# A change to a kernel

A Trainium2 kernel in Tile for eight cores. Each change is traced through the code before it is run; then its result is given, and at the end why.

## The inputs

From the reference program:

~~~python
D_MODEL = 1024
BATCH = 1
SEQ = 512
DEPTH = 2
N_MIXERS = 2
EPS = 1e-6
BLOCK = 128
RET_HEADS = D_MODEL // 256
RET_DK = 256
RET_DV = 2 * RET_DK
RET_QK = RET_HEADS * RET_DK
RET_V = RET_HEADS * RET_DV
RET_IN = 2 * RET_QK + 2 * RET_V
ROPE_BASE = 10000.0
SB_HEADS = D_MODEL // 64
SB_DH = 64
SB_IN = 3 * SB_HEADS * SB_DH
D_FF = 2816
CONV_W = 3
kernel_name = "hybrid_retention_stickbreaking_convffn"
_drawn_inputs = setup_float32
def setup_float32(seed: int = 0) -> dict:
    key = jax.random.key(0)
    ks = jax.random.split(key, 16)
    n_ret = (DEPTH + 1) // 2
    n_sb = DEPTH // 2
    nrm = lambda k, shape, fan_in: jax.random.normal(k, shape, jnp.float32) * fan_in ** -0.5
    gain = lambda k, shape: 1.0 + 0.02 * jax.random.normal(k, shape, jnp.float32)
    return {
        "x": jax.random.normal(ks[0], (BATCH, SEQ, D_MODEL), jnp.float32),
        "ret_norm": gain(ks[1], (n_ret, D_MODEL)),
        "ret_w_in": nrm(ks[2], (n_ret, D_MODEL, RET_IN), D_MODEL),
        "ret_w_out": nrm(ks[3], (n_ret, RET_V, D_MODEL), RET_V),
        "sb_norm": gain(ks[4], (n_sb, D_MODEL)),
        "sb_w_in": nrm(ks[5], (n_sb, D_MODEL, SB_IN), D_MODEL),
        "sb_w_out": nrm(ks[6], (n_sb, SB_HEADS * SB_DH, D_MODEL), SB_HEADS * SB_DH),
        "ffn_norm": gain(ks[7], (DEPTH, D_MODEL)),
        "ffn_w_up": nrm(ks[8], (DEPTH, D_MODEL, 2 * D_FF), D_MODEL),
        "ffn_conv_w": nrm(ks[9], (DEPTH, CONV_W, 2 * D_FF), CONV_W),
        "ffn_conv_b": 0.02 * jax.random.normal(ks[10], (DEPTH, 2 * D_FF), jnp.float32),
        "ffn_w_down": nrm(ks[11], (DEPTH, D_FF, D_MODEL), D_FF),
        "final_norm": gain(ks[12], (D_MODEL,)),
    }
def setup_float32(seed=0):
    import zlib
    import numpy as np
    out = dict(_drawn_inputs(seed))
    spreads = {}
    factors = {'sb_norm': 5.093, 'ffn_norm': 3.006, 'ffn_conv_b': 3.062, 'final_norm': 2.89}
    for name, (base, spread) in spreads.items():
        noise = np.random.default_rng([zlib.crc32(name.encode()), seed]).standard_normal(out[name].shape)
        drawn = base * np.exp(spread * noise) if base else spread * noise
        out[name] = __import__('jax').numpy.asarray(drawn.astype(out[name].dtype))
    for name, factor in factors.items():
        out[name] = (out[name] * factor).astype(out[name].dtype)
    return out
def setup_inputs():
    return {k: jnp.asarray(v).astype(jnp.bfloat16) for k, v in setup_float32(0).items()}
~~~

## The kernel

This version passes the check below.

~~~python
import ml_dtypes
import numpy as np
import concourse.bass as bass
from concourse import mybir
A = mybir.ActivationFunctionType
O = mybir.AluOpType
AX = mybir.AxisListType
F32 = mybir.dt.float32
B16 = mybir.dt.bfloat16
RANKS = ("core_a", "core_b", "hbm")
EPS = 1e-6
T = 256
E = 2
FT = (128, 128, 96)
def input_shard_spec():
    return {
        "x": (None, None, RANKS),
        "ret_norm": (None, RANKS),
        "sb_norm": (None, RANKS),
        "ffn_norm": (None, RANKS),
        "final_norm": (RANKS,),
        "ret_w_out": (None, RANKS, None),
        "sb_w_out": (None, RANKS, None),
        "ffn_w_down": (None, RANKS, None),
    }
def _tables():
    i = np.arange(128)
    ident = (i[:, None] == i[None, :]).astype(np.float32)
    after = -(i[:, None] > i[None, :]).astype(np.float32)
    mask = np.where(i[:, None] >= i[None, :], -1e30, 0.0).astype(np.float32)
    mats = np.concatenate([ident, after, -np.ones((128, 128)), mask, np.ones((128, 128))], 1)
    pos = np.arange(512, dtype=np.float64)
    freq = 10000.0 ** (-np.arange(0, 256, 2, dtype=np.float64) / 256)
    ang = freq[:, None] * pos[None, :]
    j = np.arange(512)
    dec = []
    for h in range(4):
        lg = np.log(1.0 - 2.0 ** (-5.0 - h))
        d = j[None, :] - i[:, None]
        dec.append(np.where(d >= 0, np.exp(np.maximum(d, 0) * lg) / 16.0, 0.0))
    b = lambda a: np.ascontiguousarray(a).astype(ml_dtypes.bfloat16)
    trig = np.concatenate([np.cos(ang), np.sin(ang), np.cos(ang)], 1)
    return b(mats), trig.astype(np.float32), np.stack(dec).astype(np.float32)
def kernel(tc, ins, outs):
    nc = tc.nc
    V, S, P, G = nc.vector, nc.scalar, nc.tensor, nc.gpsimd
    mats_d, trig_d, dec_d = _tables()
    mats_d = nc.inline_tensor(mats_d, "k_mats")
    trig_d = nc.inline_tensor(trig_d, "k_trig")
    dec_d = nc.inline_tensor(dec_d, "k_dec")
    with (
        tc.sbuf_pool(name="keep", bufs=1) as keep,
        tc.sbuf_pool(name="work", bufs=2) as work,
        tc.psum_pool(name="pmm", bufs=6) as pmm,
        tc.psum_pool(name="psm", bufs=2) as psm,
    ):
        def kt(shape, dt, name):
            return keep.tile(shape, dt, name=name)
        def wt(shape, dt, name, bufs=None):
            return work.tile(shape, dt, name=name, **({"bufs": bufs} if bufs else {}))
        def bank(name="mm"):
            return pmm.tile([128, 2, T], F32, name=name, tag="mm")
        def small(shape, name, dt=F32):
            return psm.tile(shape, dt, name=name, tag="sm")
        xin = kt([128, 4, 128], B16, "xin")
        mats = kt([128, 5, 128], B16, "mats")
        xsrc = ins["x"][0].rearrange("(b p) f -> p b f", p=128)
        nc.sync.dma_start(out=xin[:, 0:2], in_=xsrc[:, 0:2])
        nc.scalar.dma_start(out=mats[:], in_=mats_d[:, :].rearrange("p (m c) -> p m c", m=5))
        nc.sync.dma_start(out=xin[:, 2:4], in_=xsrc[:, 2:4])
        IDN, AFT, NEG, MSK, ONE = (mats[:, i, :] for i in range(5))
        gains = kt([128, 5], B16, "gains")
        for c, g in enumerate((ins["ret_norm"][0], ins["ffn_norm"][0], ins["sb_norm"][0], ins["ffn_norm"][1], ins["final_norm"][:])):
            nc.scalar.dma_start(out=gains[:, c : c + 1], in_=g.rearrange("(p o) -> p o", o=1))
        gainf = kt([128, 5], F32, "gainf")
        V.tensor_copy(gainf[:], gains[:])
        pid = nc.sync.partition_id()
        head = nc.sync.snap(pid // 2)
        wr = kt([128, 8, 4, 256], B16, "wr")
        rw = ins["ret_w_in"][0].rearrange("(k p) c -> p k c", p=128)
        def sync_after(load, *others):
            for o in others:
                if o is not None:
                    tc.add_manual_dep(
                        load.ins, o.ins.name,
                        mybir.DependencyInfo(mybir.DependencyClass.Sync, mybir.DependencyReason.DATA),
                        reason="keep the DMA queues clear for the exchanges",
                    )
        def load_wr(j, after=None):
            off = (head * 256, 1024 + head * 256, 2048 + pid * 256, 4096 + pid * 256)[j]
            sync_after(nc.sync.dma_start(out=wr[:, :, j, :], in_=rw[:, :, bass.ds(off, 256)]), after)
        trig = kt([128, 3, 512], F32, "trig")
        dec = kt([128, 512], F32, "dec")
        wro = kt([128, 2, 1024], B16, "wro")
        crow = kt([16, 352], B16, "crow")
        conv = kt([128, 3, 16], F32, "conv")
        wup = [kt([128, 8, 2, 352], B16, f"wup{l}") for l in range(2)]
        wdn = [kt([128, 3, 1024], B16, f"wdn{l}") for l in range(2)]
        wsb = kt([128, 8, 3, 128], B16, "wsb")
        wso = kt([128, 1024], B16, "wso")
        def load_ret(after):
            load_wr(2, after)
            sync_after(nc.sync.dma_start(out=trig[:], in_=trig_d[:, :].rearrange("p (m c) -> p m c", m=3)), after)
            load_wr(3)
            nc.sync.dma_start(out=dec[:], in_=dec_d[bass.ds(head, 1), :, :].rearrange("o p c -> p (o c)"))
            nc.sync.dma_start(out=wro[:], in_=ins["ret_w_out"][0].rearrange("(k p) c -> p k c", p=128))
            for l in range(2):
                for gv in range(2):
                    r = (l * 2 + gv) * 4
                    off = gv * 2816 + pid * 352
                    nc.sync.dma_start(out=crow[r : r + 3, :], in_=ins["ffn_conv_w"][l][:, bass.ds(off, 352)])
                    nc.sync.dma_start(out=crow[r + 3 : r + 4, :], in_=ins["ffn_conv_b"][l : l + 1, bass.ds(off, 352)])
        def load_up(l, kk, after):
            src = ins["ffn_w_up"][l].rearrange("(k p) c -> p k c", p=128)
            for gv in range(2):
                d = nc.sync.dma_start(out=wup[l][:, kk, gv, :], in_=src[:, kk, bass.ds(gv * 2816 + pid * 352, 352)])
                sync_after(d, after)
        def load_down(l, after):
            src = ins["ffn_w_down"][l]
            sync_after(nc.sync.dma_start(out=wdn[l][:, 0:2, :], in_=src[0:256, :].rearrange("(k p) c -> p k c", p=128)), after)
            sync_after(nc.sync.dma_start(out=wdn[l][0:96, 2, :], in_=src[256:352, :]), after)
        def load_stick(after):
            src = ins["sb_w_in"][0].rearrange("(k p) c -> p k c", p=128)
            for j in range(3):
                sync_after(nc.sync.dma_start(out=wsb[:, :, j, :], in_=src[:, :, bass.ds(j * 1024 + pid * 128, 128)]), after)
            sync_after(nc.sync.dma_start(out=wso[:], in_=ins["sb_w_out"][0]), after)
        half = kt([128, 2], F32, "nhalf")
        V.memset(half[:], -0.5)
        N_X = 18
        hs = [kt([128, T + E], B16, f"hs{h}") for h in range(2)]
        hr = [kt([128, 8, T + E], B16, f"hr{h}") for h in range(2)]
        as4 = [kt([128, 8, T + E], B16, f"as{h}") for h in range(2)]
        ar4 = [kt([128, 8, T + E], B16, f"ar{h}") for h in range(2)]
        shared = [t[:] for t in hr + ar4]
        xres = kt([128, 512], F32, "xres")
        qT = kt([128, 2, 512], B16, "qT")
        kT = kt([128, 2, 512], B16, "kT")
        vv = kt([128, 4, 256], B16, "vv")
        sqk = kt([128, 2, 2], F32, "sqk")
        steps = kt([128, 2, 2], F32, "steps")
        usb = [kt([128, 6, T + 2], F32, f"usb{h}") for h in range(2)]
        V.memset(usb[0][:, :, 0:2], 0.0)
        qS = kt([128, 512], B16, "qS")
        kS = kt([128, 512], B16, "kS")
        vS = kt([128, 4, 128], B16, "vS")
        with tc.collective(replica_groups=[list(range(8))], shared_outs=shared, sems=N_X) as cc:
            sems = list(cc.sems)
            def gather(dst, src):
                sem = sems.pop()
                inc = cc.remote_dma_broadcast_einops(dst, src, remote_sem=sem, repeat="R p f -> S p R f")
                cc.wait_inc(sem, inc, acquire=[dst])
            def alltoall(dst, src):
                sem = sems.pop()
                inc = cc.remote_dma_broadcast_einops(dst, src, remote_sem=sem, rearrange="R p S f -> S p R f")
                cc.wait_inc(sem, inc, acquire=[dst])
            def norm_scale(s, h):
                x = xres[:, h * T : (h + 1) * T]
                sq = wt([128, T], B16, "sq")
                V.tensor_mul(sq[:], x, x)
                S.activation(hs[h][:, 0:T], x, A.Copy, scale=gainf[:, s : s + 1])
                return sq
            def norm_send(h, sq):
                ps = small([128, 2], "ss")
                for b in range(2):
                    P.matmul(ps[:, b : b + 1], sq[:, b * 128 : (b + 1) * 128], ONE[:, 0:1], start=True, stop=True)
                last = V.tensor_copy(hs[h][:, T : T + 2], ps[:])
                gather(hr[h][:], hs[h][:])
                return last
            def meansq(h):
                st = wt([128, 2], F32, "st")
                V.tensor_reduce(st[:], hr[h][:, :, T : T + 2].rearrange("p r j -> p j r"), AX.X, O.add)
                V.tensor_scalar(st[:], st[:], 1.0 / 1024, EPS, O.mult, O.add)
                return st
            def rsqrt_of(h):
                st = meansq(h)
                rs = wt([128, 2], F32, "rs")
                G.tensor_tensor(rs[:], st[:], half[:], O.pow)
                return rs
            def spread(rs):
                hl = wt([128, 2, 2], B16, "rhl")
                V.tensor_copy(hl[:, 0, :], rs[:])
                V.tensor_sub(hl[:, 1, :], rs[:], hl[:, 0, :])
                ps = small([128, T], "rsp")
                for b in range(2):
                    for i in range(2):
                        P.matmul(ps[:, b * 128 : (b + 1) * 128], hl[:, i, b : b + 1].to_broadcast([128, 128]), IDN, start=i == 0, stop=i == 1)
                out = wt([128, T], F32, "rsb")
                S.copy(out[:], ps[:])
                return out
            def proj(ps, w, src, n=128):
                for k in range(8):
                    P.matmul(ps, w(k), src[:, k, 0:T], start=k == 0, stop=k == 7)
            def add_reduced(ps, h):
                x = xres[:, h * T : (h + 1) * T]
                V.tensor_add(x, ps, x)
            def retention(h):
                src = hr[h]
                t0 = h * T
                def rope(ps, dst):
                    cs, sc_ = trig[:, 0:2, t0 : t0 + T], trig[:, 1:3, t0 : t0 + T]
                    p1 = wt([128, 2, T], F32, "p1")
                    p2 = wt([128, 2, T], F32, "p2")
                    V.tensor_mul(p1[:], ps[:], cs)
                    V.tensor_mul(p2[:], ps[:], sc_)
                    V.tensor_sub(dst[:, 0, t0 : t0 + T], p1[:, 0, :], p1[:, 1, :])
                    V.tensor_add(dst[:, 1, t0 : t0 + T], p2[:, 0, :], p2[:, 1, :])
                bq = bank()
                for m in range(2):
                    proj(bq[:, m, :], lambda k: wr[:, k, 0, m * 128 : (m + 1) * 128], src)
                st = meansq(h)
                rs = wt([128, 2], F32, "rs")
                G.tensor_tensor(rs[:], st[:], half[:], O.pow)
                rope(bq, qT)
                yield "q"
                bk = bank()
                for m in range(2):
                    proj(bk[:, m, :], lambda k: wr[:, k, 1, m * 128 : (m + 1) * 128], src)
                V.tensor_scalar(steps[:, h, :], st[:], EPS, None, O.mult)
                V.tensor_mul(sqk[:, h, :], rs[:], rs[:])
                rsb = spread(rs)
                rope(bk, kT)
                yield "k"
                bv = bank()
                for b in range(2):
                    for k in range(8):
                        P.matmul(bv[:, b, :], src[:, k, b * 128 : (b + 1) * 128], wr[:, k, 2, :], start=k == 0, stop=k == 7)
                S.copy(vv[:, 2 * h : 2 * h + 2, :], bv[:])
                yield "v"
                bg = bank()
                for m in range(2):
                    proj(bg[:, m, :], lambda k: wr[:, k, 3, m * 128 : (m + 1) * 128], src)
                gs = wt([128, 2, T], F32, "gs")
                gf = wt([128, 2, T], F32, "gf")
                V.tensor_mul(gf[:], bg[:], rsb[:].unsqueeze(1).to_broadcast([128, 2, T]))
                S.activation(gs[:], gf[:], A.Silu)
                yield "g"
                nb = 2 * h + 2
                sc = wt([128, 4, T], B16, "sc")
                for sb in range(nb):
                    lo = max(sb * 128 - t0, 0)
                    ps = bank("scp")
                    for m in range(2):
                        P.matmul(ps[:, 0, lo:T], kT[:, m, sb * 128 : (sb + 1) * 128], qT[:, m, t0 + lo : t0 + T], start=m == 0, stop=m == 1)
                    off = t0 + lo - sb * 128
                    V.scalar_tensor_tensor(sc[:, sb, lo:T], ps[:, 0, lo:T], sqk[:, sb // 2, sb % 2 : sb % 2 + 1], dec[:, off : off + T - lo], O.mult, O.mult)
                yield "s"
                bo = bank()
                for m in range(2):
                    for sb in range(nb):
                        lo = max(sb * 128 - t0, 0)
                        P.matmul(bo[:, m, lo:T], vv[:, sb, m * 128 : (m + 1) * 128], sc[:, sb, lo:T], start=sb == 0, stop=sb == nb - 1)
                osq = wt([128, 2, T], B16, "osq")
                S.activation(osq[:], bo[:], A.Square)
                y = wt([128, 2, T], B16, "y")
                V.tensor_mul(y[:], bo[:], gs[:])
                yield "o"
                dst = as4[h]
                for b in range(2):
                    for n in range(2):
                        ps = bank()
                        pf = ps[:].rearrange("p a c -> p (a c)")
                        for m in range(2):
                            P.matmul(pf, y[:, m, b * 128 : (b + 1) * 128], wro[:, m, n * 512 : (n + 1) * 512], start=m == 0, stop=m == 1)
                        o = dst[:, n * 4 : n * 4 + 4, b * 128 : (b + 1) * 128]
                        (S.copy if n else V.tensor_copy)(o, pf.rearrange("p (d c) -> p d c", d=4))
                    if b == 0:
                        pss = small([128, 2], "oss")
                        for c in range(2):
                            for m in range(2):
                                P.matmul(pss[:, c : c + 1], osq[:, m, c * 128 : (c + 1) * 128], ONE[:, 0:1], start=m == 0, stop=m == 1)
                        V.tensor_copy(dst[:, :, T : T + 2], pss[:].unsqueeze(1).to_broadcast([128, 8, 2]))
                alltoall(ar4[h][:], dst[:])
                yield "end"
            def ret_reduce(h):
                rv = ar4[h]
                st = wt([128, 4, 2], F32, "st4")
                V.tensor_add(st[:], rv[:, 0:8:2, T : T + 2], rv[:, 1:8:2, T : T + 2])
                V.scalar_tensor_tensor(st[:], st[:], 1.0 / 512, steps[:, h : h + 1, :].to_broadcast([128, 4, 2]), O.mult, O.add)
                rs = wt([128, 4, 2], F32, "rs4")
                G.tensor_tensor(rs[:], st[:], half[:, 0:1].unsqueeze(1).to_broadcast([128, 4, 2]), O.pow)
                dg = wt([128, 4, 2, 128], B16, "dg4")
                for hd in range(4):
                    for b in range(2):
                        V.tensor_scalar(dg[:, hd, b, :], IDN, rs[:, hd, b : b + 1], None, O.mult)
                yield "d"
                ps = bank()
                for b in range(2):
                    for r in range(8):
                        P.matmul(ps[:, 0, b * 128 : (b + 1) * 128], rv[:, r, b * 128 : (b + 1) * 128], dg[:, r // 2, b, :], start=r == 0, stop=r == 7)
                add_reduced(ps[:, 0, :], h)
                sq = norm_scale(1, h)
                yield "r"
                norm_send(h, sq)
                yield "end"
            def reduce(s, h):
                ps = bank()
                for r in range(8):
                    P.matmul(ps[:, 0, :], IDN, ar4[h][:, r, 0:T], start=r == 0, stop=r == 7)
                add_reduced(ps[:, 0, :], h)
                sq = norm_scale(s, h)
                yield "r"
                norm_send(h, sq)
                yield "end"
            def ffn(l, h):
                src = hr[h]
                u = usb[h]
                rsb = None
                ys = wt([128, 3, T], B16, "ys")
                for m, n in enumerate(FT):
                    ps = bank()
                    for gv in range(2):
                        proj(ps[0:n, gv, :], lambda k: wup[l][:, k, gv, m * 128 : m * 128 + n], src)
                    if rsb is None:
                        rsb = spread(rsqrt_of(h))
                    j = slice(2 * m, 2 * m + 2)
                    V.tensor_mul(u[0:n, j, 2 : 2 + T], ps[0:n], rsb[0:n].unsqueeze(1).to_broadcast([n, 2, T]))
                    if h == 0:
                        G.tensor_copy(usb[1][0:n, j, 0:2], u[0:n, j, T : T + 2])
                    c = []
                    for gv in range(2):
                        w = lambda j: conv[0:n, m, (l * 2 + gv) * 4 + j : (l * 2 + gv) * 4 + j + 1]
                        ug = lambda d: u[0:n, 2 * m + gv, 2 - d : 2 - d + T]
                        c0 = wt([128, T], F32, "c0")
                        S.activation(c0[0:n], ug(0), A.Identity, bias=w(3), scale=w(2))
                        c1 = wt([128, T], F32, "c1")
                        V.scalar_tensor_tensor(c1[0:n], ug(1), w(1), c0[0:n], O.mult, O.add)
                        c2 = wt([128, T], F32, f"c2{gv}")
                        V.scalar_tensor_tensor(c2[0:n], ug(2), w(0), c1[0:n], O.mult, O.add)
                        c.append(c2)
                        if gv == 0:
                            sg = wt([128, T], F32, "sg")
                            S.activation(sg[0:n], c2[0:n], A.Silu)
                    V.tensor_mul(ys[0:n, m, :], sg[0:n], c[1][0:n])
                    yield "u"
                dst = as4[h]
                pss = [bank() for i in range(4)]
                def down(m, i):
                    n = FT[m]
                    for j in range(2):
                        d = 2 * i + j
                        P.matmul(pss[i][:, j, :], wdn[l][0:n, m, d * 128 : (d + 1) * 128], ys[0:n, m, :], start=m == 0 and j == 0, stop=m == 2 and j == 1)
                for m in range(2):
                    for i in range(4):
                        down(m, i)
                yield "d"
                for i in range(4):
                    down(2, i)
                    (V.tensor_copy if i == 2 else S.copy)(dst[:, 2 * i : 2 * i + 2, 0:T], pss[i][:])
                alltoall(ar4[h][:, :, 0:T], dst[:, :, 0:T])
                yield "end"
            def stick(h):
                src = hr[h]
                t0 = h * T
                nb = 2 * h + 2
                bqk = bank()
                for j in range(2):
                    proj(bqk[:, j, :], lambda k: wsb[:, k, j, :], src)
                rs = rsqrt_of(h)
                rsb = spread(rs)
                V.scalar_tensor_tensor(qS[:, t0 : t0 + T], bqk[:, 0, :], 0.125, rsb[:], O.mult, O.mult)
                V.tensor_mul(kS[:, t0 : t0 + T], bqk[:, 1, :], rsb[:])
                yield "qk"
                bv = bank()
                for b in range(2):
                    for k in range(8):
                        P.matmul(bv[:, 0, b * 128 : (b + 1) * 128], src[:, k, b * 128 : (b + 1) * 128], wsb[:, k, 2, :], start=k == 0, stop=k == 7)
                for b in range(2):
                    S.activation(vS[:, 2 * h + b, :], bv[:, 0, b * 128 : (b + 1) * 128], A.Copy, scale=rs[:, b : b + 1])
                yield "v"
                los = [max(sb * 128 - t0, 0) for sb in range(nb)]
                oT = wt([128, T], B16, "oT")
                parts = lambda g: [(slice(0, 2), 0)] if g < nb // 2 - 1 else [(slice(0, 1), 0), (slice(1, 2), 128)]
                sps, lss = [], []
                for hd in range(2):
                    hp = slice(hd * 64, hd * 64 + 64)
                    sp = wt([128, 4, T], B16, "sp")
                    ls = wt([128, 4, T], B16, "ls")
                    for g in reversed(range(nb // 2)):
                        ps = bank("z")
                        for e in range(2):
                            sb = 2 * g + e
                            lo = los[sb]
                            diag = sb * 128 >= t0
                            P.matmul(ps[:, e, lo:T], kS[hp, sb * 128 : (sb + 1) * 128], qS[hp, t0 + lo : t0 + T], start=True, stop=not diag)
                            if diag:
                                P.matmul(ps[:, e, lo : lo + 128], IDN, MSK, start=False, stop=True)
                        ab = wt([128, 2, T], F32, "ab")
                        ex = wt([128, 2, T], F32, "ex")
                        ll = wt([128, 2, T], F32, "ll")
                        for es, lo in parts(g):
                            z = ps[:, es, lo:T]
                            gs = slice(2 * g + es.start, 2 * g + es.stop)
                            S.activation(ab[:, es, lo:T], z, A.Abs)
                            S.activation(ex[:, es, lo:T], ab[:, es, lo:T], A.Exp, scale=-1.0)
                            S.activation(ll[:, es, lo:T], ex[:, es, lo:T], A.Ln, bias=1.0)
                            V.scalar_tensor_tensor(sp[:, gs, lo:T], z, 0.0, ll[:, es, lo:T], O.max, O.add)
                            V.scalar_tensor_tensor(ls[:, gs, lo:T], z, 0.0, ll[:, es, lo:T], O.min, O.subtract)
                    sps.append(sp)
                    lss.append(ls)
                    yield "z"
                for hd in range(2):
                    hp = slice(hd * 64, hd * 64 + 64)
                    sp, ls = sps[hd], lss[hd]
                    av = wt([128, 4, T], B16, "av")
                    for g in reversed(range(nb // 2)):
                        ps = bank("la")
                        for e in range(2):
                            sb = 2 * g + e
                            lo = los[sb]
                            mm = [(IDN, ls, sb), (AFT, sp, sb)] + [(NEG, sp, j) for j in range(sb + 1, nb)]
                            for i, (w, r, j) in enumerate(mm):
                                P.matmul(ps[:, e, los[j]:T], w, r[:, j, los[j]:T], start=i == 0, stop=i == len(mm) - 1)
                        for es, lo in parts(g):
                            gs = slice(2 * g + es.start, 2 * g + es.stop)
                            S.activation(av[:, gs, lo:T], ps[:, es, lo:T], A.Exp)
                    yield "l"
                    po = small([64, T], "po")
                    for sb in range(nb):
                        lo = los[sb]
                        P.matmul(po[:, lo:T], vS[:, sb, hp], av[:, sb, lo:T], start=sb == 0, stop=sb == nb - 1)
                    V.tensor_copy(oT[hp, :], po[:])
                yield "o"
                dst = as4[h]
                for i in range(4):
                    ps = bank()
                    for j in range(2):
                        d = 2 * i + j
                        P.matmul(ps[:, j, :], wso[:, d * 128 : (d + 1) * 128], oT[:], start=True, stop=True)
                    (S.copy if i % 2 else V.tensor_copy)(dst[:, 2 * i : 2 * i + 2, 0:T], ps[:])
                alltoall(ar4[h][:, :, 0:T], dst[:, :, 0:T])
                yield "end"
            def final(h):
                rd = bank()
                for r in range(8):
                    P.matmul(rd[:, 0, :], IDN, ar4[h][:, r, 0:T], start=r == 0, stop=r == 7)
                add_reduced(rd[:, 0, :], h)
                x = xres[:, h * T : (h + 1) * T]
                xg = wt([128, T], B16, "xg")
                S.activation(xg[:], x, A.Copy, scale=gainf[:, 4:5])
                sq = wt([128, T], B16, "sq")
                V.tensor_mul(sq[:], x, x)
                yield "r"
                ps = small([128, 2, 128], "xo", B16)
                for b in range(2):
                    P.transpose(ps[:, b, :], xg[:, b * 128 : (b + 1) * 128], IDN)
                S.copy(hs[h][:, 0:256], ps[:].rearrange("p b f -> p (b f)"))
                norm_send(h, sq)
                yield "t"
                rs = rsqrt_of(h)
                ob = wt([128, 2, 8, 128], B16, "ob")
                for b in range(2):
                    if b:
                        V.tensor_scalar(ob[:, b], hr[h][:, :, b * 128 : (b + 1) * 128], rs[:, b : b + 1], None, O.mult)
                    else:
                        S.activation(ob[:, b], hr[h][:, :, b * 128 : (b + 1) * 128], A.Copy, scale=rs[:, b : b + 1])
                    (nc.sync if b else nc.scalar).dma_start(
                        out=outs[0][0, h * T + b * 128 : h * T + (b + 1) * 128, :],
                        in_=ob[:, b].rearrange("p r f -> p (r f)"),
                    )
                yield "end"
            def go(*gens):
                for g in gens:
                    next(g)
            load_wr(0)
            load_wr(1)
            for h in range(2):
                ps = small([128, T], "xt", B16)
                for b in range(2):
                    P.transpose(ps[:, b * 128 : (b + 1) * 128], xin[:, 2 * h + b, :], IDN)
                V.tensor_copy(xres[:, h * T : (h + 1) * T], ps[:])
                last = norm_send(h, norm_scale(0, h))
            load_ret(last)
            load_up(0, slice(0, 8), None)
            a, b = retention(0), retention(1)
            go(a, a, a, a)
            for m, n in enumerate(FT):
                pc = small([128, 16], "pc", B16)
                P.transpose(pc[0:n, :], crow[:, m * 128 : m * 128 + n], IDN[0:16, 0:16])
                last = V.tensor_copy(conv[0:n, m, :], pc[0:n, :])
            go(a, b, a, b, a)
            load_down(0, last)
            ra = ret_reduce(0)
            go(b, b, ra, b, ra, b, ra, b)
            rb = ret_reduce(1)
            fa, fb = ffn(0, 0), ffn(0, 1)
            go(fa)
            load_stick(None)
            go(rb, fa, rb, fa, rb, fa, fa)
            ra = reduce(2, 0)
            load_up(1, slice(0, 4), None)
            go(fb, fb, ra, fb, ra, fb, fb)
            rb = reduce(2, 1)
            sa, sb = stick(0), stick(1)
            go(sa, sa, rb, sa, rb, sa, sa)
            load_up(1, slice(4, 8), None)
            load_down(1, None)
            go(sb, sa, sb, sa, sa, sb)
            ra = reduce(3, 0)
            go(ra, sb, ra, sb)
            fa, fb = ffn(1, 0), ffn(1, 1)
            go(sb, sb, sb)
            rb = reduce(3, 1)
            go(fa, fa, rb, fa, rb, fa, fa)
            ra = final(0)
            go(fb, fb, ra, fb, ra, fb, fb, ra)
            rb = final(1)
            go(rb, rb, rb)
~~~

## The check

Each version is built for the chip and then run in the instruction-level simulator with its race detector on. The run must end, and the outputs must be finite and agree with the reference within bounds. A version can fail by a data race, a semaphore race, a deadlock, NaN or inf, wrong values, a read of memory that it has not written, or a refusal by the build. The simulator fills memory that was never written with NaN and refuses most reads of bytes that still belong to an earlier tile. Tile gives a tile its slot at its first write; tiles of one tag take their slots in the order in which the code first writes them, while other ready work may be reordered; a deadlock over slots is found when the kernel is built.

## Change 1, to the kernel above

~~~diff
--- before.py
+++ after.py
@@ -39,7 +39,7 @@
         d = j[None, :] - i[:, None]
         dec.append(np.where(d >= 0, np.exp(np.maximum(d, 0) * lg) / 16.0, 0.0))
     b = lambda a: np.ascontiguousarray(a).astype(ml_dtypes.bfloat16)
-    trig = np.concatenate([np.cos(ang), np.sin(ang), np.cos(ang)], 1)
+    trig = np.concatenate([np.cos(ang), np.sin(ang)], 1)
     return b(mats), trig.astype(np.float32), np.stack(dec).astype(np.float32)
 def kernel(tc, ins, outs):
     nc = tc.nc
@@ -56,8 +56,9 @@
     ):
         def kt(shape, dt, name):
             return keep.tile(shape, dt, name=name)
-        def wt(shape, dt, name, bufs=None):
-            return work.tile(shape, dt, name=name, **({"bufs": bufs} if bufs else {}))
+        share = {"ab": "p1", "ex": "p2", "ll": "gf", "ob": "av"}
+        def wt(shape, dt, name):
+            return work.tile(shape, dt, name=name, tag=share.get(name, name))
         def bank(name="mm"):
             return pmm.tile([128, 2, T], F32, name=name, tag="mm")
         def small(shape, name, dt=F32):
@@ -98,32 +99,36 @@
         wdn = [kt([128, 3, 1024], B16, f"wdn{l}") for l in range(2)]
         wsb = kt([128, 8, 3, 128], B16, "wsb")
         wso = kt([128, 1024], B16, "wso")
+        def load(after, out, in_):
+            d = nc.sync.dma_start(out=out, in_=in_)
+            sync_after(d, after)
         def load_ret(after):
             load_wr(2, after)
-            sync_after(nc.sync.dma_start(out=trig[:], in_=trig_d[:, :].rearrange("p (m c) -> p m c", m=3)), after)
-            load_wr(3)
-            nc.sync.dma_start(out=dec[:], in_=dec_d[bass.ds(head, 1), :, :].rearrange("o p c -> p (o c)"))
-            nc.sync.dma_start(out=wro[:], in_=ins["ret_w_out"][0].rearrange("(k p) c -> p k c", p=128))
+            load(after, trig[:, 0:2, :], trig_d[:, :].rearrange("p (m c) -> p m c", m=2))
+            G.tensor_copy(trig[:, 2, :], trig[:, 0, :])
+            load_wr(3, after)
+            load(after, dec[:], dec_d[bass.ds(head, 1), :, :].rearrange("o p c -> p (o c)"))
+            load(after, wro[:], ins["ret_w_out"][0].rearrange("(k p) c -> p k c", p=128))
             for l in range(2):
                 for gv in range(2):
                     r = (l * 2 + gv) * 4
                     off = gv * 2816 + pid * 352
-                    nc.sync.dma_start(out=crow[r : r + 3, :], in_=ins["ffn_conv_w"][l][:, bass.ds(off, 352)])
-                    nc.sync.dma_start(out=crow[r + 3 : r + 4, :], in_=ins["ffn_conv_b"][l : l + 1, bass.ds(off, 352)])
+                    load(after, crow[r : r + 3, :], ins["ffn_conv_w"][l][:, bass.ds(off, 352)])
+                    load(after, crow[r + 3 : r + 4, :], ins["ffn_conv_b"][l : l + 1, bass.ds(off, 352)])
         def load_up(l, kk, after):
             src = ins["ffn_w_up"][l].rearrange("(k p) c -> p k c", p=128)
             for gv in range(2):
-                d = nc.sync.dma_start(out=wup[l][:, kk, gv, :], in_=src[:, kk, bass.ds(gv * 2816 + pid * 352, 352)])
-                sync_after(d, after)
+                load(after, wup[l][:, kk, gv, :], src[:, kk, bass.ds(gv * 2816 + pid * 352, 352)])
         def load_down(l, after):
             src = ins["ffn_w_down"][l]
-            sync_after(nc.sync.dma_start(out=wdn[l][:, 0:2, :], in_=src[0:256, :].rearrange("(k p) c -> p k c", p=128)), after)
-            sync_after(nc.sync.dma_start(out=wdn[l][0:96, 2, :], in_=src[256:352, :]), after)
-        def load_stick(after):
-            src = ins["sb_w_in"][0].rearrange("(k p) c -> p k c", p=128)
-            for j in range(3):
-                sync_after(nc.sync.dma_start(out=wsb[:, :, j, :], in_=src[:, :, bass.ds(j * 1024 + pid * 128, 128)]), after)
-            sync_after(nc.sync.dma_start(out=wso[:], in_=ins["sb_w_out"][0]), after)
+            load(after, wdn[l][:, 0:2, :], src[0:256, :].rearrange("(k p) c -> p k c", p=128))
+            load(after, wdn[l][0:96, 2, :], src[256:352, :])
+        def load_stick(j, after):
+            if j < 3:
+                src = ins["sb_w_in"][0].rearrange("(k p) c -> p k c", p=128)
+                load(after, wsb[:, :, j, :], src[:, :, bass.ds(j * 1024 + pid * 128, 128)])
+            else:
+                load(after, wso[:], ins["sb_w_out"][0])
         half = kt([128, 2], F32, "nhalf")
         V.memset(half[:], -0.5)
         N_X = 18
@@ -145,6 +150,11 @@
         vS = kt([128, 4, 128], B16, "vS")
         with tc.collective(replica_groups=[list(range(8))], shared_outs=shared, sems=N_X) as cc:
             sems = list(cc.sems)
+            todo = []
+            def then_load(last):
+                if todo:
+                    for f, *a in todo.pop(0):
+                        f(*a, last)
             def gather(dst, src):
                 sem = sems.pop()
                 inc = cc.remote_dma_broadcast_einops(dst, src, remote_sem=sem, repeat="R p f -> S p R f")
@@ -165,7 +175,7 @@
                     P.matmul(ps[:, b : b + 1], sq[:, b * 128 : (b + 1) * 128], ONE[:, 0:1], start=True, stop=True)
                 last = V.tensor_copy(hs[h][:, T : T + 2], ps[:])
                 gather(hr[h][:], hs[h][:])
-                return last
+                then_load(last)
             def meansq(h):
                 st = wt([128, 2], F32, "st")
                 V.tensor_reduce(st[:], hr[h][:, :, T : T + 2].rearrange("p r j -> p j r"), AX.X, O.add)
@@ -262,7 +272,7 @@
                         for m in range(2):
                             P.matmul(pf, y[:, m, b * 128 : (b + 1) * 128], wro[:, m, n * 512 : (n + 1) * 512], start=m == 0, stop=m == 1)
                         o = dst[:, n * 4 : n * 4 + 4, b * 128 : (b + 1) * 128]
-                        (S.copy if n else V.tensor_copy)(o, pf.rearrange("p (d c) -> p d c", d=4))
+                        last = (S.copy if n else V.tensor_copy)(o, pf.rearrange("p (d c) -> p d c", d=4))
                     if b == 0:
                         pss = small([128, 2], "oss")
                         for c in range(2):
@@ -270,6 +280,7 @@
                                 P.matmul(pss[:, c : c + 1], osq[:, m, c * 128 : (c + 1) * 128], ONE[:, 0:1], start=m == 0, stop=m == 1)
                         V.tensor_copy(dst[:, :, T : T + 2], pss[:].unsqueeze(1).to_broadcast([128, 8, 2]))
                 alltoall(ar4[h][:], dst[:])
+                then_load(last)
                 yield "end"
             def ret_reduce(h):
                 rv = ar4[h]
@@ -277,16 +288,17 @@
                 V.tensor_add(st[:], rv[:, 0:8:2, T : T + 2], rv[:, 1:8:2, T : T + 2])
                 V.scalar_tensor_tensor(st[:], st[:], 1.0 / 512, steps[:, h : h + 1, :].to_broadcast([128, 4, 2]), O.mult, O.add)
                 rs = wt([128, 4, 2], F32, "rs4")
-                G.tensor_tensor(rs[:], st[:], half[:, 0:1].unsqueeze(1).to_broadcast([128, 4, 2]), O.pow)
-                dg = wt([128, 4, 2, 128], B16, "dg4")
-                for hd in range(4):
-                    for b in range(2):
-                        V.tensor_scalar(dg[:, hd, b, :], IDN, rs[:, hd, b : b + 1], None, O.mult)
+                for b in range(2):
+                    G.tensor_tensor(rs[:, :, b], st[:, :, b], half[:, 0:1].to_broadcast([128, 4]), O.pow)
+                dg = wt([128, 2, 4, 128], B16, "dg4")
+                for b in range(2):
+                    for hd in range(4):
+                        V.tensor_scalar(dg[:, b, hd, :], IDN, rs[:, hd, b : b + 1], None, O.mult)
                 yield "d"
                 ps = bank()
                 for b in range(2):
                     for r in range(8):
-                        P.matmul(ps[:, 0, b * 128 : (b + 1) * 128], rv[:, r, b * 128 : (b + 1) * 128], dg[:, r // 2, b, :], start=r == 0, stop=r == 7)
+                        P.matmul(ps[:, 0, b * 128 : (b + 1) * 128], rv[:, r, b * 128 : (b + 1) * 128], dg[:, b, r // 2, :], start=r == 0, stop=r == 7)
                 add_reduced(ps[:, 0, :], h)
                 sq = norm_scale(1, h)
                 yield "r"
@@ -310,6 +322,7 @@
                     ps = bank()
                     for gv in range(2):
                         proj(ps[0:n, gv, :], lambda k: wup[l][:, k, gv, m * 128 : m * 128 + n], src)
+                    yield "m"
                     if rsb is None:
                         rsb = spread(rsqrt_of(h))
                     j = slice(2 * m, 2 * m + 2)
@@ -331,7 +344,7 @@
                             sg = wt([128, T], F32, "sg")
                             S.activation(sg[0:n], c2[0:n], A.Silu)
                     V.tensor_mul(ys[0:n, m, :], sg[0:n], c[1][0:n])
-                    yield "u"
+                    yield "c"
                 dst = as4[h]
                 pss = [bank() for i in range(4)]
                 def down(m, i):
@@ -345,8 +358,9 @@
                 yield "d"
                 for i in range(4):
                     down(2, i)
-                    (V.tensor_copy if i == 2 else S.copy)(dst[:, 2 * i : 2 * i + 2, 0:T], pss[i][:])
+                    last = (V.tensor_copy if i == 2 else S.copy)(dst[:, 2 * i : 2 * i + 2, 0:T], pss[i][:])
                 alltoall(ar4[h][:, :, 0:T], dst[:, :, 0:T])
+                then_load(last)
                 yield "end"
             def stick(h):
                 src = hr[h]
@@ -368,57 +382,49 @@
                     S.activation(vS[:, 2 * h + b, :], bv[:, 0, b * 128 : (b + 1) * 128], A.Copy, scale=rs[:, b : b + 1])
                 yield "v"
                 los = [max(sb * 128 - t0, 0) for sb in range(nb)]
+                sp = wt([128, 4, 2, T], B16, "sp")
+                ls = wt([128, 4, 2, T], B16, "ls")
+                av = wt([128, 4, 2, T], B16, "av")
+                zs = {}
+                for sb in reversed(range(nb)):
+                    ps = zs[sb] = bank("z")
+                    lo = los[sb]
+                    diag = sb * 128 >= t0
+                    for hd in range(2):
+                        hp = slice(hd * 64, hd * 64 + 64)
+                        P.matmul(ps[:, hd, lo:T], kS[hp, sb * 128 : (sb + 1) * 128], qS[hp, t0 + lo : t0 + T], start=hd == 0, stop=hd == 1 and not diag)
+                    if diag:
+                        P.matmul(ps[:, :, lo : lo + 128], IDN, MSK.unsqueeze(1).to_broadcast([128, 2, 128]), start=False, stop=True)
+                yield "z"
+                def chain(sb):
+                    lo = los[sb]
+                    z = zs[sb][:, :, lo:T]
+                    ab = wt([128, 2, T], F32, "ab")[:, :, lo:T]
+                    ex = wt([128, 2, T], F32, "ex")[:, :, lo:T]
+                    ll = wt([128, 2, T], F32, "ll")[:, :, lo:T]
+                    S.activation(ab, z, A.Abs)
+                    S.activation(ex, ab, A.Exp, scale=-1.0)
+                    S.activation(ll, ex, A.Ln, bias=1.0)
+                    V.scalar_tensor_tensor(sp[:, sb, :, lo:T], z, 0.0, ll, O.max, O.add)
+                    V.scalar_tensor_tensor(ls[:, sb, :, lo:T], z, 0.0, ll, O.min, O.subtract)
+                chain(nb - 1)
+                for sb in reversed(range(nb)):
+                    if sb:
+                        chain(sb - 1)
+                    lo = los[sb]
+                    ps = bank("la")
+                    mm = [(IDN, ls, sb), (AFT, sp, sb)] + [(NEG, sp, j) for j in reversed(range(sb + 1, nb))]
+                    for i, (w, r, j) in enumerate(mm):
+                        P.matmul(ps[:, :, los[j] : T], w, r[:, j, :, los[j] : T], start=i == 0, stop=i == len(mm) - 1)
+                    S.activation(av[:, sb, :, lo:T], ps[:, :, lo:T], A.Exp)
+                    yield "l"
                 oT = wt([128, T], B16, "oT")
-                parts = lambda g: [(slice(0, 2), 0)] if g < nb // 2 - 1 else [(slice(0, 1), 0), (slice(1, 2), 128)]
-                sps, lss = [], []
+                po = psm.tile([64, 2, T], F32, name="po", tag="sm")
                 for hd in range(2):
-                    hp = slice(hd * 64, hd * 64 + 64)
-                    sp = wt([128, 4, T], B16, "sp")
-                    ls = wt([128, 4, T], B16, "ls")
-                    for g in reversed(range(nb // 2)):
-                        ps = bank("z")
-                        for e in range(2):
-                            sb = 2 * g + e
-                            lo = los[sb]
-                            diag = sb * 128 >= t0
-                            P.matmul(ps[:, e, lo:T], kS[hp, sb * 128 : (sb + 1) * 128], qS[hp, t0 + lo : t0 + T], start=True, stop=not diag)
-                            if diag:
-                                P.matmul(ps[:, e, lo : lo + 128], IDN, MSK, start=False, stop=True)
-                        ab = wt([128, 2, T], F32, "ab")
-                        ex = wt([128, 2, T], F32, "ex")
-                        ll = wt([128, 2, T], F32, "ll")
-                        for es, lo in parts(g):
-                            z = ps[:, es, lo:T]
-                            gs = slice(2 * g + es.start, 2 * g + es.stop)
-                            S.activation(ab[:, es, lo:T], z, A.Abs)
-                            S.activation(ex[:, es, lo:T], ab[:, es, lo:T], A.Exp, scale=-1.0)
-                            S.activation(ll[:, es, lo:T], ex[:, es, lo:T], A.Ln, bias=1.0)
-                            V.scalar_tensor_tensor(sp[:, gs, lo:T], z, 0.0, ll[:, es, lo:T], O.max, O.add)
-                            V.scalar_tensor_tensor(ls[:, gs, lo:T], z, 0.0, ll[:, es, lo:T], O.min, O.subtract)
-                    sps.append(sp)
-                    lss.append(ls)
-                    yield "z"
-                for hd in range(2):
-                    hp = slice(hd * 64, hd * 64 + 64)
-                    sp, ls = sps[hd], lss[hd]
-                    av = wt([128, 4, T], B16, "av")
-                    for g in reversed(range(nb // 2)):
-                        ps = bank("la")
-                        for e in range(2):
-                            sb = 2 * g + e
-                            lo = los[sb]
-                            mm = [(IDN, ls, sb), (AFT, sp, sb)] + [(NEG, sp, j) for j in range(sb + 1, nb)]
-                            for i, (w, r, j) in enumerate(mm):
-                                P.matmul(ps[:, e, los[j]:T], w, r[:, j, los[j]:T], start=i == 0, stop=i == len(mm) - 1)
-                        for es, lo in parts(g):
-                            gs = slice(2 * g + es.start, 2 * g + es.stop)
-                            S.activation(av[:, gs, lo:T], ps[:, es, lo:T], A.Exp)
-                    yield "l"
-                    po = small([64, T], "po")
                     for sb in range(nb):
                         lo = los[sb]
-                        P.matmul(po[:, lo:T], vS[:, sb, hp], av[:, sb, lo:T], start=sb == 0, stop=sb == nb - 1)
-                    V.tensor_copy(oT[hp, :], po[:])
+                        P.matmul(po[:, hd, lo:T], vS[:, sb, hd * 64 : hd * 64 + 64], av[:, sb, hd, lo:T], start=sb == 0, stop=sb == nb - 1)
+                    (S.copy if hd else V.tensor_copy)(oT[hd * 64 : hd * 64 + 64, :], po[:, hd, :])
                 yield "o"
                 dst = as4[h]
                 for i in range(4):
@@ -426,8 +432,9 @@
                     for j in range(2):
                         d = 2 * i + j
                         P.matmul(ps[:, j, :], wso[:, d * 128 : (d + 1) * 128], oT[:], start=True, stop=True)
-                    (S.copy if i % 2 else V.tensor_copy)(dst[:, 2 * i : 2 * i + 2, 0:T], ps[:])
+                    last = (S.copy if i % 2 else V.tensor_copy)(dst[:, 2 * i : 2 * i + 2, 0:T], ps[:])
                 alltoall(ar4[h][:, :, 0:T], dst[:, :, 0:T])
+                then_load(last)
                 yield "end"
             def final(h):
                 rd = bank()
@@ -461,6 +468,18 @@
             def go(*gens):
                 for g in gens:
                     next(g)
+            todo += [
+                [],
+                [(load_ret,), (load_up, 0, slice(0, 8))],
+                [(load_down, 0)],
+                [(load_stick, 0)],
+                [(load_stick, 1)],
+                [(load_stick, 2)],
+                [(load_stick, 3)],
+                [(load_up, 1, slice(0, 4))],
+                [(load_up, 1, slice(4, 8))],
+                [(load_down, 1)],
+            ]
             load_wr(0)
             load_wr(1)
             for h in range(2):
@@ -468,40 +487,32 @@
                 for b in range(2):
                     P.transpose(ps[:, b * 128 : (b + 1) * 128], xin[:, 2 * h + b, :], IDN)
                 V.tensor_copy(xres[:, h * T : (h + 1) * T], ps[:])
-                last = norm_send(h, norm_scale(0, h))
-            load_ret(last)
-            load_up(0, slice(0, 8), None)
+                norm_send(h, norm_scale(0, h))
             a, b = retention(0), retention(1)
             go(a, a, a, a)
             for m, n in enumerate(FT):
                 pc = small([128, 16], "pc", B16)
                 P.transpose(pc[0:n, :], crow[:, m * 128 : m * 128 + n], IDN[0:16, 0:16])
-                last = V.tensor_copy(conv[0:n, m, :], pc[0:n, :])
+                V.tensor_copy(conv[0:n, m, :], pc[0:n, :])
             go(a, b, a, b, a)
-            load_down(0, last)
             ra = ret_reduce(0)
             go(b, b, ra, b, ra, b, ra, b)
             rb = ret_reduce(1)
             fa, fb = ffn(0, 0), ffn(0, 1)
-            go(fa)
-            load_stick(None)
-            go(rb, fa, rb, fa, rb, fa, fa)
+            go(fa, rb, fa, fa, rb, fa, fa, rb, fa, fa, fa)
             ra = reduce(2, 0)
-            load_up(1, slice(0, 4), None)
-            go(fb, fb, ra, fb, ra, fb, fb)
+            go(fb, fb, fb, ra, fb, fb, ra, fb)
+            nc.scalar.preload_act_table_set("natural_log_exp_and_others")
+            go(fb, fb)
             rb = reduce(2, 1)
             sa, sb = stick(0), stick(1)
-            go(sa, sa, rb, sa, rb, sa, sa)
-            load_up(1, slice(4, 8), None)
-            load_down(1, None)
-            go(sb, sa, sb, sa, sa, sb)
+            go(sa, sa, rb, sa, rb, sa, sb, sa, sa, sb, sa, sb)
             ra = reduce(3, 0)
-            go(ra, sb, ra, sb)
+            go(sb, ra, sb, ra, sb, sb, sb, sb)
+            rb = reduce(3, 1)
             fa, fb = ffn(1, 0), ffn(1, 1)
-            go(sb, sb, sb)
-            rb = reduce(3, 1)
-            go(fa, fa, rb, fa, rb, fa, fa)
+            go(fa, fa, fa, rb, fa, fa, rb, fa, fa, fa)
             ra = final(0)
-            go(fb, fb, ra, fb, ra, fb, fb, ra)
+            go(fb, fb, fb, ra, fb, fb, ra, fb, fb, fb, ra)
             rb = final(1)
             go(rb, rb, rb)
~~~

### Trace

1. Hunks in order.
 - `_tables`: `trig` becomes [128, 1024].
 - `wt`: tags shared, ab→p1, ex→p2, ll→gf, ob→av.
 - Loads go through `load`; `trig[:, 2, :]` is filled by GpSimd; `load_stick` is split by j.
 - `todo`/`then_load` issue loads after each exchange.
 - `ret_reduce`: pow per b, `dg` reordered.
 - `ffn`: an extra yield "m".
 - `stick`: both heads in one PSUM bank; sp, ls, av become [128, 4, 2, T]; `po` becomes [64, 2, T].
 - The `go` sequences change; one activation table preload is added.

2. Are all three trig planes right? The DMA writes planes 0:2 (cos, sin) and `G.tensor_copy(trig[:, 2, :], trig[:, 0, :])` writes cos into plane 2. `rope` reads 0:2 and 1:3, so cos, sin and sin, cos as before. Tile orders the copy after the DMA and the reads after the copy. Both operands are SBUF, so GpSimd may touch them.

3. Do the shared tags fit? p1, p2 and gf are [128, 2, 256] fp32, 2048 bytes; ab, ex and ll have the same shape. av is 4·2·256·2 = 4096 bytes and ob is 2·8·128·2 = 4096 bytes. p1, p2 and gf are last used in retention, ob only in `final`. sp, ls and av grow by 3·2·2048 = 12 KiB; the removed private slots give back 3·2·2048 + 2·4096 = 20 KiB. The total shrinks.

4. Does each load precede its readers? `then_load` calls fall in this order:
 - send 0: nothing; send 1: `load_ret` and `load_up(0)`.
 - retention a end: `load_down(0)`; `ret_reduce(0)` send: stick 0; retention b end: stick 1; `ret_reduce(1)` send: stick 2; ffn fa end: stick 3.
 - `reduce(2,0)` send: `load_up(1, 0:4)`; fb end: `load_up(1, 4:8)`; `reduce(2,1)` send: `load_down(1)`.
 That is ten, the length of `todo`. wr planes 2 and 3 are written before `go(a, a, a, a)`, wdn[0] before `ffn(0,0)`, wsb before `sa`, wup[1] before `ffn(1,0)`. `f(*a, last)` matches `load_up(l, kk, after)` and `load_stick(j, after)`. Every read has its writer earlier in the code.

5. Do the generators run out or fall short?
 - ffn yields 6 + "d" + "end" = 8. `go(fa, rb, fa, fa, rb, fa, fa, rb, fa, fa, fa)` has 8 fa and 3 rb. fb of layer 0 has 6 + 2; layer 1 has 8 of each.
 - `stick(0)`: qk, v, z, l, l, o, end = 7, and `sa` occurs 7 times. `stick(1)`: 9, and `sb` occurs 3 + 6 times.
 - `final(0)` occurs 3 times, each `reduce` twice.
 Exchanges: 2 + 2 + 2 + 2 + 2 + 2 + 2 + 2 + 2 = 18 = `N_X`. The counts agree.

6. `ret_reduce`: `dg[:, b, hd, :]` is written and `dg[:, b, r // 2, :]` read, the same index order. `rs[:, :, b]` is [128, 4] with step 2 and both b are written before use. The pow operands are in SBUF. Closed.

7. Can the bank slots lock? `stick(1)` holds z3, z2, z1, z0, four of six. `chain(3)` and `chain(2)` read z3 and z2, which need no further bank; la3 takes the fifth, and the bank of `reduce(3,0)` the sixth. z3 is freed by its chain, so later la tiles follow. A wait on the arrival of `ar4[0]` does not depend on these banks, since `stick(0)` has already sent. No cycle appears.

8. The `la` loop, nb = 4, los = [0, 0, 0, 128]. sb = 3: `chain(2)` is issued, then IDN and AFT over 128:256. sb = 2: `chain(1)`, then IDN start over 0:256 for both heads (512 columns, one bank), AFT, NEG with j = 3 over 128:256. sb = 0: NEG with j = 3, 2, 1. Each j has had its `chain` before, and only `los[j]:T` of sp is read, the part written. K is 128 in all. Values and extents hold.

9. `po` is 2·256·4 = 2048 bytes, one bank. Head 0's group ends before head 1's `start` clears bits; the data stay. Later sb accumulate inside the range that sb = 0 opened. The VectorE copy of head 0 and the matmuls of head 1 touch one bank, but Tile serializes two engines on a bank within a tile. `lhsT` spans all 128 partitions for either head. Closed.

10. The z tile now: for hd 0, `kS[0:64]` with `qS[0:64]` goes into `ps[:, 0, lo:T]` with start; for hd 1, `kS[64:128]` with `qS[64:128]` goes into `ps[:, 1, lo:T]` without start. Are the written-bits right? Head 0's start clears the whole 2 KiB bank over all four quadrants, so head 1 finds clear bits and overwrites; the mask matmul then adds to both. In program order the arithmetic is sound.

11. Are those two writes kept apart in time? Head 0 contracts over partitions 0–63, so it sits on the lower row groups; head 1 over 64–127, on the upper ones. The Trainium skill's page "TensorE: Matmul & The Clock Gate" says that matmuls in distinct row groups run concurrently, starting about 4 ns apart. Here each streams 256 columns (sb = 0, lo = 0), over 100 ns, into one bank and the same four quadrants.
 The page "PSUM — Partial Sum Buffer" says different row tiles may not access one bank at the same time, that software must order them, and that doing so raises a collision or wrong sums. Two TensorE instructions get only queue order from Tile, which does not suffice across row tiles.

12. Does any line stand between them? The loop `for hd in range(2)` issues the two matmuls back to back with no semaphore and no other instruction. The mask matmul comes after both. In the old code `ps = bank("z")` lay inside the head loop, so each bank got matmuls of one row tile; that separation is what the hunk removed. It happens on the first trip, `stick(0)`, sb = 1, lo = 128, with 128 columns each, and on every sb after it.

13. Remaining places. In `down`, K is 96 or 128 from partition 0, so row groups overlap. The scalar copy into `oT[64:128]` starts at a quadrant boundary. The arguments of `preload_act_table_set` cannot be judged from the printed lines; the Trainium skill does not say what the call checks.

14. Weighing: loads, counts, tags, slots and attention arithmetic close. One fault stays open, the two heads' score matmuls from different row tiles into one PSUM bank with nothing ordering them, present on every schedule from `stick(0)` on. The forecast is a PSUM bank conflict reported as a race; the remaining doubt is whether the detector follows row tiles within TensorE.

Verdict before the run: it fails with a data race (chance of passing: 24 in 100).

### Result

The version failed with a data race.

~~~text
concourse.bass_interp.WorkerRaceCondition: Worker process crashed during simulation: 2 (exit code 1), 3 (exit code 1), 4 (exit code 1), 5 (exit code 1), 7 (exit code 1)
Worker 2 raised bass_rust.PsumBankConflict: PSUM bank conflict (core 1): PE WRITE(z_995) and the earlier PE WRITE(z_995) both use PSUM bank 4, partitions 0-31, and nothing orders them: the earlier instruction is PE instruction #876 and engine PE is only synchronized with PE instructions through #826. PSUM collision: two Tensor Engine matmuls from different row tiles (stationary operands at SBUF partitions 0 and 64, tiling mode 64x128) write the same PSUM bank quadrant (partitions 0-127 and 0-127) without ordering. The PE array runs different row tiles of one tiling mode concurrently; on trn2 t [cut]
Prior Instruction I-996 :  PE Matmult out=[dt.float32@z_995_set+128:[[512, 128], [1, 128]]] in=[dt.bfloat16@qS_152_set+128:[[512, 64], [1, 128]], dt.bfloat16@kS_153_set+128:[[512, 64], [1, 128]]] start_tensor_calc=True stop_tensor_calc=False tile_size=(64, 128) tile_position=(0, 0) ldweights=False  layer=timed_kernel
Current Instruction I-997 :  PE Matmult out=[dt.float32@z_995_set+384:[[512, 128], [1, 128]]] in=[dt.bfloat16@qS_152_set+32896:[[512, 64], [1, 128]], dt.bfloat16@kS_153_set+32896:[[512, 64], [1, 128]]] start_tensor_calc=False stop_tensor_calc=False tile_size=(64, 128) tile_position=(64, 0) ldweights=False  layer=timed_kernel
Prior Instruction Traceback:
File "kernel.py", line 509, in kernel
go(sa, sa, rb, sa, rb, sa, sb, sa, sa, sb, sa, sb)
File "kernel.py", line 470, in go
next(g)
File "kernel.py", line 395, in stick
P.matmul(ps[:, hd, lo:T], kS[hp, sb * 128 : (sb + 1) * 128], qS[hp, t0 + lo : t0 + T], start=hd == 0, stop=hd == 1 and not diag)
E
~~~

## Trying a fix

Steps 10 to 12 found it: I-996 and I-997 write z_995, bank 4, from row tiles (0, 0) and (64, 0), PE synchronized only through #826. A repair needs one row tile for both heads; zero-padded keys supply it and keep the shared bank. The message is cut after "on trn2 t".

~~~diff
--- before.py
+++ after.py
@@ -147,5 +147,6 @@
         V.memset(usb[0][:, :, 0:2], 0.0)
         qS = kt([128, 512], B16, "qS")
-        kS = kt([128, 512], B16, "kS")
+        kS = kt([128, 2, 512], B16, "kS")
+        V.memset(kS[:], 0.0)
         vS = kt([128, 4, 128], B16, "vS")
         with tc.collective(replica_groups=[list(range(8))], shared_outs=shared, sems=N_X) as cc:
@@ -373,5 +374,7 @@
                 rsb = spread(rs)
                 V.scalar_tensor_tensor(qS[:, t0 : t0 + T], bqk[:, 0, :], 0.125, rsb[:], O.mult, O.mult)
-                V.tensor_mul(kS[:, t0 : t0 + T], bqk[:, 1, :], rsb[:])
+                for hd in range(2):
+                    hp = slice(hd * 64, hd * 64 + 64)
+                    V.tensor_mul(kS[hp, hd, t0 : t0 + T], bqk[hp, 1, :], rsb[hp, :])
                 yield "qk"
                 bv = bank()
@@ -392,6 +395,5 @@
                     diag = sb * 128 >= t0
                     for hd in range(2):
-                        hp = slice(hd * 64, hd * 64 + 64)
-                        P.matmul(ps[:, hd, lo:T], kS[hp, sb * 128 : (sb + 1) * 128], qS[hp, t0 + lo : t0 + T], start=hd == 0, stop=hd == 1 and not diag)
+                        P.matmul(ps[:, hd, lo:T], kS[:, hd, sb * 128 : (sb + 1) * 128], qS[:, t0 + lo : t0 + T], start=hd == 0, stop=hd == 1 and not diag)
                     if diag:
                         P.matmul(ps[:, :, lo : lo + 128], IDN, MSK.unsqueeze(1).to_broadcast([128, 2, 128]), start=False, stop=True)
~~~

Each score matmul now contracts over all 128 partitions from partition 0, so both heads use the same row tile and queue order suffices. The other head's query rows meet zeros from the memset, so the scores keep their values. `kS` grows by 1024 bytes per partition, inside the 8 KiB that the change released; no tile, bank or yield is added. The remaining risk is a later fault in the reordered exchanges or in the `la` and `po` groups that the stop at `z_995` hid. Chance of passing: 84 in 100.

The patched version passed the check.

The run confirms the cure: both heads' score matmuls share one row tile, so queue order suffices. The patched version was not run on a chip. "A repair needs one row tile for both heads" is too narrow: a bank per head would do too. The patch gives up the overlap of the two 64-row matmuls, splits the `kS` write and adds a memset; the shared bank stays. The check reports no other fault.

## Why change 1 failed

The deciding rule, that different row tiles may not access one bank at the same time and software must order them, comes from the Trainium skill's page "PSUM — Partial Sum Buffer". Before the change, `ps = bank("z")` inside the head loop gave each head its own banks.

A chip would be harmed too: the PSUM page measured error 1004 for such writes at 4 or more fp32 columns. This kernel on a chip: not run.

The trace in hindsight. The forecast was right, and steps 11 and 12 decided it. Step 12 has one false remark: "each bank got matmuls of one row tile". In the old code a diagonal bank also took `P.matmul(ps[:, e, lo : lo + 128], IDN, MSK, ...)`, which spans all 128 rows; what the old code kept apart was the two heads' 64-row tiles. The counts recompute: 12 KiB against 20 KiB, ten loads, 18 exchanges, 7 and 9 yields. The result settles step 14's doubt about row tiles within TensorE. Step 13's doubt about `preload_act_table_set` is settled for this check, since the patched version keeps that line and passed.

To carry over. When a change merges matmuls that contract over different partition ranges, here 0-63 and 64-127, into one PSUM bank, check the stationary operands' start partitions: different row tiles of one tiling mode that write the same quadrants of a bank need separate banks, a real ordering, or operands rearranged so that all share one row tile.
